# A change to a kernel

A Trainium2 kernel in Tile. Each change is traced through the code before it is run; then its result is given, and at the end why.

## The inputs

From the reference program:

~~~python
D_MODEL = 2048
BATCH = 1
SEQ = 256
DEPTH = 1
RET_H = 4
RET_DK = 256
RET_DV = 256
RET_W = RET_H * RET_DK
HG_H = 8
HG_DK = 128
HG_DV = 128
HG_W = HG_H * HG_DK
CHUNK = 128
IN_SIZES = [RET_W] * 4 + [HG_W] * 4 + [D_MODEL] * 2
IN_COLS = sum(IN_SIZES)
D_FF = 5632
CONV_W = 3
ROPE_BASE = 10000.0
NORM_EPS = 1e-6
HEAD_EPS = 1e-5
kernel_name = "hybrid_retention_hgrn2_convffn_adaln"
_drawn_inputs = setup_inputs
def setup_inputs(seed: int = 0) -> dict:
    key = jax.random.key(seed)
    ks = jax.random.split(key, 20)
    f32 = jnp.float32
    L = DEPTH
    nrm = lambda k, shape, scale: jax.random.normal(k, shape, f32) * scale
    x = nrm(ks[0], (BATCH, SEQ, D_MODEL), 1.0)
    c = nrm(ks[1], (BATCH, D_MODEL), 1.0)
    offset = jax.random.randint(ks[2], (BATCH, 1), 0, 1024, dtype=jnp.int32)
    positions = offset + jnp.arange(SEQ, dtype=jnp.int32)[None, :]
    return {
        "x": x,
        "c": c,
        "positions": positions,
        "w_ada": nrm(ks[3], (L, D_MODEL, 6 * D_MODEL), D_MODEL ** -0.5),
        "b_ada": nrm(ks[4], (L, 6 * D_MODEL), 0.01),
        "g_norm1": 1.0 + nrm(ks[5], (L, D_MODEL), 0.01),
        "w_in": nrm(ks[6], (L, D_MODEL, IN_COLS), D_MODEL ** -0.5),
        "w_ret_o": nrm(ks[7], (L, RET_H * RET_DV, D_MODEL), (RET_H * RET_DV) ** -0.5),
        "w_hg_o": nrm(ks[8], (L, HG_H * HG_DV, D_MODEL), (HG_H * HG_DV) ** -0.5),
        "w_out": nrm(ks[9], (L, D_MODEL, D_MODEL), D_MODEL ** -0.5),
        "hg_lb": nrm(ks[10], (L + 1, HG_W), 1.0),
        "g_norm2": 1.0 + nrm(ks[11], (L, D_MODEL), 0.01),
        "w_up": nrm(ks[12], (L, D_MODEL, 2 * D_FF), D_MODEL ** -0.5),
        "conv_w": nrm(ks[13], (L, CONV_W, 2 * D_FF), CONV_W ** -0.5),
        "conv_b": nrm(ks[14], (L, 2 * D_FF), 0.01),
        "w_down": nrm(ks[15], (L, D_FF, D_MODEL), D_FF ** -0.5),
        "g_final": 1.0 + nrm(ks[16], (D_MODEL,), 0.01),
    }
def setup_inputs(seed=0):
    import zlib
    import numpy as np
    out = dict(_drawn_inputs(seed))
    spreads = {}
    factors = {'b_ada': 3.334,
     'g_norm1': 8.0,
     'hg_lb': 3.11,
     'g_norm2': 8.0,
     'conv_b': 8.0,
     'g_final': 5.79}
    for name, (base, spread) in spreads.items():
        noise = np.random.default_rng([zlib.crc32(name.encode()), seed]).standard_normal(out[name].shape)
        drawn = base * np.exp(spread * noise) if base else spread * noise
        out[name] = __import__('jax').numpy.asarray(drawn.astype(out[name].dtype))
    for name, factor in factors.items():
        out[name] = (out[name] * factor).astype(out[name].dtype)
    return out
~~~

## The kernel

This version passes the check below. Parts that the changes do not touch are left out, as marked.

~~~python
import math
from collections import deque
from contextlib import ExitStack
from itertools import chain
import numpy as np
import concourse.bass as bass
import concourse.tile as tile
from concourse import mybir
from concourse._compat import with_exitstack
F32 = mybir.dt.float32
F32R = mybir.dt.float32r
BF16 = mybir.dt.bfloat16
I32 = mybir.dt.int32
AF = mybir.ActivationFunctionType
ALU = mybir.AluOpType
P = 128
D = 2048
T = 256
NT = T // P
KT = D // P
RH, RD = 4, 256
HH, HD = 8, 128
W1 = 1024
FF = 5632
FT = FF // P
G = 512
NORM_EPS = 1e-6
HEAD_EPS = 1e-5
FIRST = 4
RESIDENT = 2
ADA_EVERY = 11
LAG = 1
NOSYNC = mybir.DependencyInfo(mybir.DependencyClass.NoSync, mybir.DependencyReason.DATA)
SMALL = 70
C_RQ, C_RK, C_RV, C_RG, C_HQ, C_HF, C_HI, C_HG = (i * W1 for i in range(8))
C_GA, C_GB = 8 * W1, 8 * W1 + D
ATT = (C_HF, C_HF + G, C_HQ, C_HQ + G, C_HI, C_HI + G, C_RQ, C_RQ + G, C_RK, C_RK + G, C_RV, C_RV + G)
ROWS = (C_HI, C_HI + G, C_RV, C_RV + G)
GW = 2 * G
LEVELS = (64, 32, 16, 8, 4, 2, 1)
TWO_PI = 2.0 * math.pi
def _two_pi_parts():
    a = np.float32(6.28125)
    b = np.float32(round((TWO_PI - float(a)) * 2**18) / 2**18)
    c = np.float32(TWO_PI - float(a) - float(b))
    return float(a), float(b), float(c)
class Kernel:
    def __init__(self, ctx, tc, a):
        self.tc, self.nc, self.a = tc, tc.nc, a
        self.consts = ctx.enter_context(tc.tile_pool(name="consts", bufs=1))
        self.wp = ctx.enter_context(tc.tile_pool(name="wp", bufs=1))
        self.sb = ctx.enter_context(tc.tile_pool(name="sb", bufs=1))
        self.ps = ctx.enter_context(tc.tile_pool(name="ps", bufs=1, space=bass.MemoryType.PSUM))
        self.dram = ctx.enter_context(tc.tile_pool(name="dram", bufs=1, space=bass.MemoryType.DRAM))
        self.back = [deque(), deque()]
        self.rate = [0.0, 0.0]
        self.credit = [0.0, 0.0]
        self.n = 0
        self.ordered = True
    def blk(self, shape, dtype=F32, name="b"):
        self.n += 1
        return self.sb.tile(shape, dtype, name=f"{name}_{self.n}", tag="k4", bufs=27)
    def s2(self, shape, dtype=F32, name="m"):
        self.n += 1
        return self.sb.tile(shape, dtype, name=f"{name}_{self.n}", tag="k2", bufs=5)
    def s1(self, shape, dtype=F32, name="h"):
        self.n += 1
        return self.sb.tile(shape, dtype, name=f"{name}_{self.n}", tag="k1", bufs=7)
    def small(self, shape, dtype=F32, name="s", bufs=3):
        self.n += 1
        return self.sb.tile(shape, dtype, name=f"{name}_{self.n}", tag=name, bufs=bufs)
    def pg(self):
        self.n += 1
        t = self.ps.tile([P, 2, G], F32, name=f"pg_{self.n}", tag="pg", bufs=2)
        return [t[:, 0, :], t[:, 1, :], t]
    def po(self):
        self.n += 1
        return self.ps.tile([P, G], F32, name=f"po_{self.n}", tag="po", bufs=4)
    def po2(self):
        return [self.po(), self.po(), None]
    def parts(self, ps, rows):
        w = 1 if rows else 2
        if ps[2] is not None:
            z = ps[2]
            return [(slice(0, 2 * w), z if rows else z.rearrange("p u (j t) -> p (u j) t", j=2))]
        return [(slice(u * w, (u + 1) * w), ps[u].rearrange("p (j t) -> p j t", j=w)) for u in range(2)]
    def start(self, gen, q=0):
        self.back[q].append(gen)
        return gen
    def pace(self, q, us, steps):
        self.rate[q] = us / steps
        self.credit[q] = 0.0
    def turn(self, q):
        try:
            return next(self.back[q][0])
        except StopIteration:
            self.back[q].popleft()
            return 0.0
    def pump(self, part=1.0):
        for q in (1, 0):
            if not self.back[q]:
                self.credit[q] = 0.0
                continue
            self.credit[q] += self.rate[q] * part
            while self.back[q] and self.credit[q] > 0:
                us = self.turn(q)
                if us is None:
                    self.credit[q] = 0.0
                else:
                    self.credit[q] -= us
    def pin(self, ins):
        if self.ordered:
            self.tc.keep_in_program_order(ins)
        return ins
    def finish(self, *gens):
        for q in (1, 0):
            while any(g is b for b in self.back[q] for g in gens):
                self.turn(q)
    def load(self, src, m, w):
        self.n += 1
        raw = self.wp.tile([P, m, w], F32, name=f"raw_{self.n}", tag="raw", bufs=12)
        self.pin(self.nc.sync.dma_start(out=raw, in_=src))
        return raw
    def upper(self, src, m, w, gain=None):
        raw = self.load(src, m, w)
        if gain is not None:
            self.pin(self.nc.vector.tensor_tensor(raw, raw, gain[:, None, :].to_broadcast([P, m, w]), ALU.mult))
        self.n += 1
        wh = self.wp.tile([P, m, w], F32R, name=f"wh_{self.n}", tag="wh", bufs=4)
        wl = self.wp.tile([P, m, w], F32R, name=f"wl_{self.n}", tag="wl", bufs=4)
        self.pin(self.nc.scalar.activation(wh, raw, AF.Copy))
        return raw, wh, wl
    def rest(self, parts):
        raw, wh, wl = parts
        self.last = self.nc.vector.tensor_tensor(wl, raw, wh.bitcast(F32), ALU.subtract)
        self.pin(self.last)
        return wh, wl
    def pieces(self, src, kts, gain=None):
        uppers = []
        for k in range(0, kts, 2):
            m = min(2, kts - k)
            while len(uppers) <= k // 2 + (gain is not None) and 2 * len(uppers) < kts:
                at = 2 * len(uppers)
                z = min(2, kts - at)
                uppers.append(self.upper(src[:, at : at + z, :], z, G, gain))
            wh, wl = self.rest(uppers[k // 2])
            uppers[k // 2] = None
            yield [(k + j, wh[:, j, :], wl[:, j, :]) for j in range(m)]
    def mm_rows(self, ps, act, wh, wl, first, last, tiles=range(NT)):
        nc = self.nc
        for t in tiles:
            hi = act[:, t * P : (t + 1) * P]
            lo = act[:, T + t * P : T + (t + 1) * P]
            nc.tensor.matmul(ps[t], lhsT=hi, rhs=wh, start=first, stop=False)
            nc.tensor.matmul(ps[t], lhsT=hi, rhs=wl, start=False, stop=False)
            nc.tensor.matmul(ps[t], lhsT=lo, rhs=wh, start=False, stop=last)
    def mm_cols(self, ps, act, wh, wl, first, last):
        nc = self.nc
        hi, lo = act[:, :T], act[:, T:]
        for j in range(4):
            cs = slice(j * P, (j + 1) * P)
            opens = first and j % 2 == 0
            out = ps[j // 2][:, j % 2 * T : (j % 2 + 1) * T]
            nc.tensor.matmul(out, lhsT=wh[:, cs], rhs=hi, start=opens, stop=False, skip_group_check=True)
            nc.tensor.matmul(out, lhsT=wh[:, cs], rhs=lo, start=False, stop=False, skip_group_check=True)
            nc.tensor.matmul(out, lhsT=wl[:, cs], rhs=hi, start=False, stop=last, skip_group_check=True)
    def products(self, mm, ps, src, act, k0, kts, hold=0, first=True, last=True, gain=None):
        held = []
        for step in self.pieces(src[:, k0 : k0 + kts, :], kts, gain):
            for kt, wh, wl in step:
                if kt >= kts - hold:
                    held.append((kt, wh, wl))
                else:
                    mm(ps, act(k0 + kt), wh, wl, first and kt == 0, last and kt == kts - 1)
            self.pump(len(step) / 2)
        for t in range(NT if held else 0):
            for kt, wh, wl in held:
                mm(ps, act(k0 + kt), wh, wl, kt == 0, kt == kts - 1, [t])
        return ps
    def rows(self, src, act, k0=0, kts=KT, ps=None):
        return self.parts(self.products(self.mm_rows, ps or self.pg(), src, act, k0, kts), True)
    def put_split(self, dst, src):
        nc = self.nc
        nc.scalar.activation(dst[:, :, :T], src, AF.Copy)
        nc.vector.tensor_tensor(dst[:, :, T:], src, dst[:, :, :T].bitcast(F32), ALU.subtract)
    def constants(self):
        nc, a, c = self.nc, self.a, self.consts
        self.ones = c.tile([P, P], F32, name="ones")
        nc.vector.memset(self.ones, 1.0)
        self.eps1 = c.tile([P, 1], F32, name="eps1")
        nc.vector.memset(self.eps1, NORM_EPS)
        self.eps2 = c.tile([P, 1], F32, name="eps2")
        nc.vector.memset(self.eps2, HEAD_EPS)
        self.halfpi = c.tile([P, 1], F32, name="halfpi")
        nc.vector.memset(self.halfpi, math.pi / 2)
        self.silu = []
        self.sc = c.tile([P, D + 1], F32, name="sc")
        nc.vector.memset(self.sc[:, D:], 1.0)
        rows = [self.blk([1, GW], name="crow") for _ in range(2)]
        for u, row in enumerate(rows):
            nc.scalar.dma_start(out=row, in_=a["c"][:, u * GW : (u + 1) * GW])
        self.small_loads(nc.scalar, ("ident", "gn1"))
        for u in range(4):
            at = slice(u * G, (u + 1) * G)
            ps = self.po()
            nc.tensor.matmul(ps, lhsT=self.ones[0:1, :], rhs=rows[u // 2][:, u % 2 * G : (u % 2 + 1) * G], start=True, stop=True)
            self.silu.append((self.sc[:, at], ps))
    def small_loads(self, engine, names):
        for name in names:
            ap = self.a[name]
            t = self.consts.tile(list(ap.shape), ap.dtype, name=name)
            self.tc.keep_in_program_order(engine.dma_start(out=t, in_=ap))
            setattr(self, name, t)
    def rstd(self, ss, n, eps, cols, name="rs"):
        nc = self.nc
        r = self.small([P, cols], name=name)
        nc.scalar.activation(r, ss, AF.Sqrt, bias=eps, scale=1.0 / n)
        nc.vector.reciprocal(r, r)
        return r
    def load_x(self):
        out = [self.blk([P, 4, T], name="xT") for _ in range(4)]
        for i, z in enumerate(out):
            self.pin(self.nc.sync.dma_start(out=z, in_=self.a["xT"][:, 4 * i : 4 * i + 4, :]))
        return out
    def load_rows(self, j):
        z = self.blk([P, NT, G], name="xr")
        self.nc.sync.dma_start(out=z, in_=self.a["xR"][:, :, j * G : (j + 1) * G])
        return z
    def token_rstd(self, parts):
        nc = self.nc
        ps = self.po()[:, :NT]
        for i, z in enumerate(parts):
            for t in range(NT):
                nc.tensor.matmul(
                    ps[:, t : t + 1],
                    lhsT=z[:, t * P : (t + 1) * P],
                    rhs=self.ones[:, 0:1],
                    start=i == t == 0,
                    stop=i == len(parts) - 1,
                    skip_group_check=True,
                )
        q = self.small([P, NT], name="rq")
        nc.scalar.activation(q, ps, AF.Sqrt, bias=self.eps1, scale=1.0 / D)
        self.pin(nc.vector.reciprocal(q, q))
        ps = self.po()[:, :T]
        for t in range(NT):
            nc.tensor.matmul(ps[:, t * P : (t + 1) * P], lhsT=q[:, t : t + 1].to_broadcast([P, P]), rhs=self.ident, start=True, stop=True)
        return ps
    def sqrt_table(self):
        z = self.small([P, 1], name="warm")
        self.tc.keep_in_program_order(self.nc.scalar.activation(z, self.eps1, AF.Sqrt))
    def norm_x(self):
# ... lines 253 to 269 left out
        return parts
    def modulated(self, dst, x, k, sc, sh):
        act = self.nc.scalar.activation
        h = self.s1([P, T], name="h")
        self.pin(act(dst[:, :T], x, AF.Identity, bias=sh[:, k : k + 1], scale=sc[:, k : k + 1]))
        if k == 0:
            self.pin(self.nc.vector.tensor_scalar(h, x, sc[:, k : k + 1], sh[:, k : k + 1], ALU.mult, ALU.add))
        else:
            self.pin(act(h, x, AF.Identity, bias=sh[:, k : k + 1], scale=sc[:, k : k + 1]))
        self.pin(self.nc.vector.tensor_tensor(dst[:, T:], h, dst[:, :T].bitcast(F32), ALU.subtract))
    def turn_rows(self, ps, x, k, diag, t):
        for i in range(2):
            cols = slice((k + i) % 4 * P, ((k + i) % 4 + 1) * P)
            at = slice((NT * i + t) * P, (NT * i + t + 1) * P)
            self.pin(self.nc.tensor.matmul(ps[:, at], lhsT=x[k // 4][:, t, cols], rhs=diag[:, t, :], start=True, stop=True))
    def scaled(self, x, rs):
        z = self.s2([P, NT, 2 * P], name="xs")
        self.pin(self.nc.scalar.activation(z[:, 0, :], x[:, 0, :], AF.Copy, scale=rs[0]))
        self.pin(self.nc.vector.tensor_scalar(z[:, 1, :], x[:, 1, :], rs[1], None, ALU.mult))
        return z
    def turn_scaled(self, ps, z):
        for t in range(NT):
            for i in range(2):
                at = slice((NT * i + t) * P, (NT * i + t + 1) * P)
                self.pin(self.nc.tensor.transpose(ps[:, at], z[:, t, i * P : (i + 1) * P], self.ident))
    def modulated_half(self, ps, k, sc, sh, t):
        z = ps.rearrange("p (j t) -> p j t", j=2)
        h = self.s1([P, 2, P], name="hh")
        for i in range(2):
            j = k + i
            src = z[:, i, t * P : (t + 1) * P]
            if i == 1 and k + t == 0:
                self.pin(self.nc.vector.tensor_scalar(h[:, i, :], src, sc[:, j : j + 1], sh[:, j : j + 1], ALU.mult, ALU.add))
            else:
                self.pin(self.nc.scalar.activation(h[:, i, :], src, AF.Identity, bias=sh[:, j : j + 1], scale=sc[:, j : j + 1]))
        return h
    def split_half(self, dst, h, t, apart=False):
        nc = self.nc
        for i in (slice(0, 1), slice(1, 2)) if apart else (slice(0, 2),):
            hi, lo = [dst[:, i, u * T + t * P : u * T + (t + 1) * P] for u in range(2)]
            self.pin(nc.vector.tensor_copy(hi, h[:, i, :]))
            self.pin(nc.vector.tensor_tensor(lo, h[:, i, :], hi.bitcast(F32), ALU.subtract))
    def modulated2(self, dst, ps, k, sc, sh):
        nc = self.nc
        z = ps.rearrange("p (j t) -> p j t", j=2)
        hs = [self.s1([P, T], name="h") for _ in range(2)]
        for i, h in enumerate(hs):
            j = k + i
            self.pin(nc.scalar.activation(h, z[:, i, :], AF.Identity, bias=sh[:, j : j + 1], scale=sc[:, j : j + 1]))
        for i, h in enumerate(hs):
            self.pin(nc.vector.tensor_copy(dst[:, i, :T], h))
            self.pin(nc.vector.tensor_tensor(dst[:, i, T:], h, dst[:, i, :T].bitcast(F32), ALU.subtract))
    def times(self, k, n, r):
        x = self.xT[k // 4][:, k % 4 : k % 4 + n, :]
        ins = self.nc.vector.tensor_tensor(x, x, r[:, None, :].to_broadcast([P, n, T]), ALU.mult)
        self.pin(ins)
        return ins
    def ada_dot(self, src):
        nc = self.nc
        part = self.small([P, 2], name="dot", bufs=6)
        for u, w in enumerate((GW, D + 1 - GW)):
            raw = self.load(src[:, u * GW : u * GW + w], 1, w)
            dot = self.pin(nc.vector.scalar_tensor_tensor(raw[:, 0, :], raw[:, 0, :], 1.0, self.sc[:, u * GW : u * GW + w], ALU.mult, ALU.mult, accum_out=part[:, u : u + 1]))
            if not self.ordered:
                self.tc.add_manual_dep(dot.ins, self.last.ins.name, NOSYNC, reason="behind the weights traced ahead of it")
            yield 1.15
        return part
    def scale_shift(self, name, k, sc, sh, gn):
        act = self.nc.scalar.activation
        kk = slice(k, k + 1)
        part = yield from self.ada_dot(self.a[name][k, 0])
        self.pin(act(sc[:, kk], part[:, 0:1], AF.Identity, bias=part[:, 1:2]))
        self.pin(act(sc[:, kk], gn[:, kk], AF.Identity, bias=gn[:, kk], scale=sc[:, kk]))
        part = yield from self.ada_dot(self.a[name][k, 1])
        self.pin(act(sh[:, kk], part[:, 0:1], AF.Identity, bias=part[:, 1:2]))
    def gate_cols(self, name):
        gate = self.consts.tile([P, KT], F32, name=name)
        for k in range(KT):
            kk = slice(k, k + 1)
            part = yield from self.ada_dot(self.a[name][k])
            self.nc.scalar.activation(gate[:, kk], part[:, 0:1], AF.Identity, bias=part[:, 1:2])
        self.gate[name] = gate
    def gate_row(self, name):
        ps = self.po()[:KT, :P]
        self.nc.tensor.transpose(ps, self.gate[name], self.ident)
        piece = self.s1([KT, P], name="gr")
        self.nc.scalar.activation(piece, ps, AF.Copy)
        row = self.dram.tile([1, D], F32, name=f"{name}_row")
        self.nc.sync.dma_start(out=row.rearrange("o (k p) -> k (o p)", p=P), in_=piece)
        self.gate[name] = row
    def row(self, src, j, name):
        g = self.s2([P, G], name=name)
        self.nc.sync.dma_start(out=g, in_=src[:, j * G : (j + 1) * G].to_broadcast([P, G]))
        return g
    def ada2(self):
        for k in range(KT):
            yield from self.scale_shift("ada2", k, self.sc2, self.sh2, self.gn2)
    def trig(self):
        nc, c = self.nc, self.consts
        self.cos = c.tile([P, T], F32, name="cos")
        self.sin = c.tile([P, T], F32, name="sin")
# ... lines 371 to 376 left out
        magic = 12582912.0
        nc.vector.tensor_scalar(n, ang, 1.0 / TWO_PI, magic, ALU.mult, ALU.add)
        nc.vector.tensor_scalar(n, n, magic, None, ALU.subtract)
        yield 1.0
        for part in _two_pi_parts():
            nc.vector.scalar_tensor_tensor(ang, n, -part, ang, ALU.mult, ALU.add)
        nc.vector.tensor_scalar(ang, ang, 3.1415925, -3.1415925, ALU.min, ALU.max)
        nc.scalar.activation(n, ang, AF.Abs)
        nc.scalar.activation(self.sin, ang, AF.Sin)
        nc.scalar.activation(self.cos, n, AF.Sin, bias=self.halfpi, scale=-1.0)
        yield 1.3
    def lower_bound(self):
        nc, c = self.nc, self.consts
        self.lb = c.tile([P, HH], F32, name="lb")
        self.lb1 = c.tile([P, HH], F32, name="lb1")
# ... lines 392 to 396 left out
        nc.scalar.activation(e, e, AF.Exp)
        nc.vector.tensor_tensor(m, e[:, 0, :], e[:, 1, :], ALU.add)
        nc.vector.reciprocal(m, m)
        nc.vector.tensor_tensor(self.lb, e[:, 0, :], m, ALU.mult)
        nc.vector.tensor_scalar(self.lb1, self.lb, -1.0, 1.0, ALU.mult, ALU.add)
        yield 1.0
    def to_T(self, src, b):
        ps = self.po()
        for j in range(2):
            for t in range(NT):
                self.nc.tensor.transpose(ps[:, (2 * j + t) * P : (2 * j + t + 1) * P], src[:, t, (b + j) * P : (b + j + 1) * P], self.ident)
        return ps.rearrange("p (j t) -> p j t", j=2)
    def masked(self, at, lev, n, ps):
        shape = [P, 8, 4, 16 // n, n]
        dst = at.rearrange("p h (c z b u n) -> p (h c) z b u n", c=2, z=4, u=2, n=n)[:, :, :, :, 1, :]
        msk = self.lmask[:, lev, :].rearrange("p (z b n) -> p z b n", z=4, n=n)[:, None].to_broadcast(shape)
        src = ps.rearrange("p j (b n) -> p j b n", n=n)[:, :, None].to_broadcast(shape)
        self.nc.vector.copy_predicated(dst, msk, src)
    def hgrn(self, hb, hf, hq, v, gates):
        nc = self.nc
        f = self.blk([P, 4, T], name="f")
        k = self.blk([P, 4, T], name="k")
        b = self.blk([P, 4, T], name="b")
        nc.scalar.activation(f, hf, AF.Sigmoid)
        yield 3.0
        for h in range(4):
            g = slice(4 * hb + h, 4 * hb + h + 1)
            nc.scalar.activation(f[:, h, :], f[:, h, :], AF.Identity, bias=self.lb[:, g], scale=self.lb1[:, g])
            if h % 2:
                yield 1.0
        nc.scalar.activation(k, f, AF.Identity, bias=self.ones[:, 0:1], scale=-1.0)
        yield 1.0
        nc.vector.tensor_scalar(f, f, 2.0**-116, None, ALU.max)
        nc.scalar.activation(f, f, AF.Sqrt)
        yield 3.3
        nc.scalar.activation(f, f, AF.Ln)
        yield 3.3
        for h in range(4):
            for c in range(2):
                x = slice(c * P, (c + 1) * P)
                nc.vector.tensor_tensor_scan(b[:, h, x], self.ones, f[:, h, x], 0.0, ALU.mult, ALU.add)
            yield 0.7
        f = None
        q = self.blk([P, 4, T], name="q")
        nc.scalar.activation(q, hq, AF.Silu)
        yield 2.0
        at = self.blk([P, 4, T], name="at")
        nc.gpsimd.memset(at, 0.0)
        ke = self.s2([P, 4, P], name="ke")
        qe = self.s2([P, 4, P], name="qe")
        nc.scalar.activation(qe, b[:, :, P:], AF.Exp, scale=2.0)
        nc.vector.tensor_tensor(qe, qe, q[:, :, P:], ALU.mult)
        nc.vector.tensor_tensor(ke, b[:, :, P - 1 : P].to_broadcast([P, 4, P]), b[:, :, :P], ALU.subtract)
        nc.scalar.activation(ke, ke, AF.Exp, scale=2.0)
        nc.vector.tensor_tensor(ke, ke, k[:, :, :P], ALU.mult)
        yield 1.8
        ps = self.po()
        for h in range(4):
            nc.tensor.matmul(ps[:, h * P : (h + 1) * P], lhsT=ke[:, h, :], rhs=qe[:, h, :], start=True, stop=True)
        a01 = self.s2([P, 4, P], name="a01")
        nc.scalar.activation(a01, ps.rearrange("p (h t) -> p h t", h=4), AF.Copy)
        ps = self.po()
        for j in range(8):
            c, h = j // 4, j % 4
            for z in range(c * P, (c + 1) * P, 32):
                nc.tensor.matmul(ps[z % P : z % P + 32, j * 32 : (j + 1) * 32], lhsT=k[:, h, z : z + 32], rhs=q[:, h, z : z + 32], start=True, stop=True)
        for c in range(2):
            dst = at[:, :, c * P : (c + 1) * P].rearrange("p h (z x) -> p h z x", x=32)
            msk = self.ident.bitcast(I32).rearrange("p (z x) -> p z x", x=32)[:, None].to_broadcast([P, 4, 4, 32])
            src = ps[:, 4 * c * 32 : 4 * (c + 1) * 32].rearrange("p (h x) -> p h x", h=4)[:, :, None, :].to_broadcast([P, 4, 4, 32])
            nc.vector.copy_predicated(dst, msk, src)
            yield 0.7
        kt = self.blk([P, 4, T], name="kt")
        nc.gpsimd.memset(kt, 0.0)
        for lev, n in enumerate(LEVELS[:-2]):
            def halves(z):
                return z.rearrange("p h (b n) -> p (h b) n", n=2 * n)
            bb, qq, kk, kd = halves(b), halves(q), halves(k), halves(kt)
            e = halves(self.blk([P, 4, T], name="e"))
            nc.vector.tensor_tensor(e, bb, bb[:, :, n - 1 : n].to_broadcast([P, 2 * T // n, 2 * n]), ALU.subtract)
            eq = self.s2([P, 2 * T], name="eq")
# ... lines 478 to 485 left out
            for h in range(4):
                for c in range(2):
                    j = 2 * h + c
                    if n >= 32:
                        for z in range(0, P, 2 * n):
                            cols = slice(j * 64 + z // 2, j * 64 + z // 2 + n)
                            at_z = z + c * n
                            nc.tensor.matmul(ps[at_z : at_z + n, h * n : (h + 1) * n], lhsT=kt[:, h, c * P + z : c * P + z + n], rhs=eq[:, cols], start=True, stop=True)
                        continue
                    for z in range(0, P, 32):
                        q16 = slice(j * 64 + z // 2, j * 64 + z // 2 + 16)
                        nc.tensor.matmul(ps[z : z + 32, j * 16 : (j + 1) * 16], lhsT=kt[:, h, c * P + z : c * P + z + 32], rhs=eq[:, q16], start=True, stop=True)
            if n >= 32:
                for z in range(0, P, 2 * n):
                    for c in range(2):
                        dst = at[z : z + n, :, c * P + z + n : c * P + z + 2 * n]
                        src = ps[z + c * n : z + (c + 1) * n, : 4 * n]
                        nc.scalar.activation(dst, src.rearrange("p (h t) -> p h t", h=4), AF.Copy)
                yield 0.1
                continue
            self.masked(at, lev, n, ps[:, : 8 * 16].rearrange("p (j x) -> p j x", j=8))
            yield 0.7
        def fours(z):
            return z.rearrange("p h (c b n) -> p (h c) b n", c=2, n=4)
        bb, qq, kk, kd = fours(b), fours(q), fours(k), fours(kt)
        e = fours(self.blk([P, 4, T], name="e"))
        nc.vector.tensor_tensor(e, bb, bb[:, :, :, 1:2].to_broadcast([P, 8, 32, 4]), ALU.subtract)
        eq = self.blk([P, 8, P], name="eq2")
        eqv = eq.rearrange("p j (l b n) -> p j l b n", l=2, n=2)
        nc.scalar.activation(eqv[:, :, 0], e[:, :, :, 2:], AF.Exp, scale=2.0)
# ... lines 516 to 519 left out
        nc.scalar.activation(e3, e3, AF.Exp, scale=2.0)
        nc.scalar.activation(eqv[:, :, 1, :, 0], qq[:, :, :, 1], AF.Copy)
        nc.scalar.activation(kd[:, :, :, 2], kk[:, :, :, 2], AF.Copy)
        nc.vector.tensor_tensor(eqv[:, :, 0], eqv[:, :, 0], qq[:, :, :, 2:], ALU.mult)
        nc.vector.tensor_tensor(kd[:, :, :, :2], e[:, :, :, :2], kk[:, :, :, :2], ALU.mult)
        yield 1.5
        nc.vector.tensor_tensor(eqv[:, :, 1, :, 1], e3, qq[:, :, :, 3], ALU.mult)
        ps = self.po()
# ... lines 528 to 563 left out
    def rope(self, src):
        nc = self.nc
        tmp = self.blk([P, 4, T], name="rtmp")
        cos, sin = (z[:, None, :].to_broadcast([P, 4, T]) for z in (self.cos, self.sin))
        nc.vector.tensor_tensor(tmp, src, sin, ALU.mult)
        yield 1.1
        nc.vector.tensor_tensor(src, src, cos, ALU.mult)
        yield 1.1
        s, t = (z.rearrange("p (h u) t -> p h u t", u=2) for z in (src, tmp))
        nc.vector.tensor_tensor(s[:, :, 0, :], s[:, :, 0, :], t[:, :, 1, :], ALU.subtract)
        nc.vector.tensor_tensor(s[:, :, 1, :], s[:, :, 1, :], t[:, :, 0, :], ALU.add)
        yield 1.2
    def retention(self, hb, rq, rk, v, gates):
        nc = self.nc
        yield from self.rope(rq)
# ... lines 579 to 615 left out
    def gated(self, o, gate):
        if gate is not None:
            self.nc.vector.tensor_tensor(o, o, gate, ALU.mult)
            yield 1.1
        out = []
        for b in range(0, 4, 2):
            og = self.blk([P, 2, 2 * T], F32R, name="og")
            self.put_split(og, self.to_T(o, b))
            out.append(og)
            yield 0.8
        return out
    def run(self):
# ... lines 628 to 632 left out
        s1 = c.tile([P, KT], F32, name="s1")
        t1 = c.tile([P, KT], F32, name="t1")
        self.sc2 = c.tile([P, KT], F32, name="sc2")
        self.sh2 = c.tile([P, KT], F32, name="sh2")
        self.oh, self.orr = [None, None], [None, None]
        hT = [None] * 8
        def act(k):
            return hT[k // 2][:, k % 2, :]
        def ada1(k):
            if k > 0 and k % 2 == 0:
                ins = self.times(k, 2, rx_sb)
                self.tc.add_manual_dep(ins.ins, self.last.ins.name, NOSYNC, reason="behind the weights traced ahead of it")
            yield from self.scale_shift("ada1", k, s1, t1, self.gn1)
            if k % 2 == 0:
                hT[k // 2] = self.blk([P, 2, 2 * T], F32R, name="hT")
            self.modulated(act(k), self.xT[k // 4][:, k % 4, :], k, s1, t1)
            yield 0.7
        accs = [self.blk([P, NT, G] if c0 in ROWS else [P, 4, T], name="p") for c0 in ATT]
        done = [0] * len(ATT)
        mms = [self.mm_rows if c0 in ROWS else self.mm_cols for c0 in ATT]
        def take(g, ps, fresh):
            for at, z in self.parts(ps, ATT[g] in ROWS):
                dst = accs[g][:, at, :]
                if fresh:
                    nc.scalar.activation(dst, z, AF.Copy)
                else:
                    nc.vector.tensor_tensor(dst, dst, z, ALU.add)
        ada = [ada1(k) for k in range(KT)]
        for _ in range(3):
            next(ada[0])
        rx = self.token_rstd(parts)
        rx_sb = c.tile([P, T], F32, name="rx_sb")
        ps = [self.po2(), self.po2(), self.pg(), self.pg()][:FIRST]
        for k in range(2):
            for i in range(4 if k else 1):
                if k and i == 1:
                    self.times(k, 1, rx)
                next(ada[k])
# ... lines 671 to 674 left out
            rests = [self.rest(z) for z in uppers[:ahead]]
            for _ in ada[k]:
                pass
            for g in range(FIRST):
                if g >= ahead:
                    rests.append(self.rest(uppers[g] if g < len(uppers) else self.upper(a["wa"][g][:, k : k + 1, :], 1, G)))
                wh, wl = rests[g]
                if k == g == 0:
                    self.pin(nc.scalar.activation(rx_sb, rx, AF.Copy))
                mms[g](ps[g], act(k), wh[:, 0, :], wl[:, 0, :], k == 0, k == 1 and g >= RESIDENT)
        for _ in range(2):
            next(ada[2])
        self.ordered = False
        for gen in ada[2:]:
            self.start(gen, 1)
        for g in range(FIRST):
            done[g] = 2
            if g >= RESIDENT:
                take(g, ps[g], True)
        self.pace(1, 4, ADA_EVERY / 2)
        self.pace(0, 3.5, 24)
        work = 2 * FIRST
        g = FIRST
        att, gates = [], []
        small = False
        while min(done) < KT:
            if work > SMALL and not small:
                small = True
                self.small_loads(nc.sync, ("freq", "lbT", "lmask"))
                self.start(self.trig())
                self.start(self.lower_bound())
            have = min(KT, 2 + int((work - LAG) / ADA_EVERY))
            m = have - done[g]
            if m > 0:
                self.finish(*ada[:have])
                if g < RESIDENT:
                    self.products(mms[g], ps[g], a["wa"][g], act, done[g], m, first=False, last=have == KT)
                    if have == KT:
                        take(g, ps[g], True)
                else:
                    take(g, self.products(mms[g], self.pg(), a["wa"][g], act, done[g], m), done[g] == 0)
                done[g] = have
                work += m
                for hb in range(2):
                    for kind, first in ((self.hgrn, 0), (self.retention, 6)):
                        gs = [first + hb, first + 2 + hb, first + 4 + hb]
                        if g in gs and min(done[i] for i in gs) == KT:
                            self.pace(0, 14.0, 24)
                            att.append(self.start(kind(hb, *(accs[i] for i in gs), gates)))
            else:
                work += 0.5
            g = (g + 1) % len(ATT)
            if have == KT and done[0] < KT:
                g = min(i for i in range(len(ATT)) if done[i] < KT)
        self.xT = None
        del accs
        self.small_loads(nc.sync, ("gn2", "convw"))
        g1 = self.start(self.gate_cols("gate1"), 1)
        ada2 = self.start(self.ada2(), 1)
        self.pace(0, 143.0, 88)
        self.pace(1, 68.0, 96)
        sgb, sga = [], []
        for j in range(4):
            ps = self.rows(a["wb"][j], act)
            gt = self.blk([P, NT, G], name="gt")
            for at, z in ps:
                nc.scalar.activation(gt[:, at, :], z, AF.Silu)
            gates.append(gt)
        og = [[], []]
        def gating(i):
            for hb in range(2):
                og[i] += yield from self.gated((self.oh, self.orr)[i][hb], gates[2 + hb] if i else None)
        att.append(self.start(gating(0)))
        att.append(self.start(gating(1)))
        for j in range(8):
            gt = self.blk([P, NT, G], name="gt")
            for at, z in self.rows(a["wab"][j], act):
                nc.scalar.activation(gt[:, at, :], z, AF.Sigmoid)
            (sgb if j < 4 else sga).append(gt)
        hT = None
        self.finish(*att)
        self.pace(1, 44.0, 60)
        for j in range(4):
            for at, z in self.rows(a["whg"][j], lambda k: og[0][k // 2][:, k % 2, :], 0, 8):
                nc.vector.tensor_tensor(sgb[j][:, at, :], sgb[j][:, at, :], z, ALU.mult)
        og[0] = None
        mT = []
        def merged(m):
            yield 0.8
            for b in range(0, 4, 2):
                z = self.blk([P, 2, 2 * T], F32R, name="mT")
                self.put_split(z, self.to_T(m, b))
                mT.append(z)
                yield 0.8
        self.pace(0, 10.0, 16)
        merges = []
        for j in range(4):
            for at, z in self.rows(a["wret"][j], lambda k: og[1][k // 2][:, k % 2, :], 0, 8):
                nc.vector.tensor_tensor(sga[j][:, at, :], sga[j][:, at, :], z, ALU.mult)
            nc.vector.tensor_tensor(sga[j], sga[j], sgb[j], ALU.add)
            merges.append(self.start(merged(sga[j])))
        og = sga = sgb = None
        self.finish(g1)
# ... lines 778 to 781 left out
        def actm(k):
            if k // 2 >= len(mT):
                self.finish(*merges)
            return mT[k // 2][:, k % 2, :]
        ss = self.small([P, NT, 4], name="ss", bufs=2)
        for j in range(4):
            last = j == 3
            x1.append(self.load_rows(j))
            if not last:
                g = self.row(self.gate["gate1"], j, "g1")
            if j == 2:
                g3 = self.row(self.gate["gate1"], 3, "g1")
            elif last:
                g = g3
            ps = self.products(self.mm_rows, self.po2() if last else self.pg(), a["wout"][j], actm, 0, KT, hold=4 * last, gain=g if last else None)
            if last:
                g = None
                self.finish(ada2)
                up = self.pieces(a["wup"][0], KT)
                up = chain([next(up), next(up)], up)
                self.ordered = True
            if last:
                break
            for t in range(NT):
                self.residual(x1[j], ps, g, ss, j, t)
            if j == 2:
                part = self.row_part(ss)
        mT = None
        diag = self.s1([P, NT, P], name="diag")
        rs, turned, scaled = [], [], []
        h2T = [self.blk([P, 2, 2 * T], F32R, name="h2T") for _ in range(2)]
        begun = [next(up), next(up)]
        pu = self.pg()[:2] + self.pg()[:2]
        def half(j, t):
            return self.modulated_half(turned[j], 2 * j, self.sc2, self.sh2, t)
        def wide(j, t):
            for kt, wh, wl in begun[j]:
                self.up_wide(pu, h2T[j][:, kt % 2, :], wh, t, kt == t == 0)
        for t in range(NT):
            self.residual(x1[3], ps, g, None, 3, t)
            if t == 1:
# ... lines 823 to 843 left out
        def act2(k):
            while len(h2T) < KT // 2 and 2 * len(h2T) <= k + 4:
                j = len(h2T)
                while len(scaled) < min(j + 2 + (j == 2), KT // 2):
                    i = len(scaled)
                    scaled.append(None if i < len(turned) else self.scaled(x1[i // 2][:, :, i % 2 * 2 * P : (i % 2 + 1) * 2 * P], rs))
                if j >= len(turned):
                    turned.append(self.po())
                    self.turn_scaled(turned[j], scaled[j])
                h2T.append(self.blk([P, 2, 2 * T], F32R, name="h2T"))
                self.modulated2(h2T[j], turned[j], 2 * j, self.sc2, self.sh2)
            return h2T[k // 2][:, k % 2, :]
# ... lines 856 to 869 left out
    def residual(self, x, ps, g, ss, j, t):
        nc = self.nc
        z = ps[t]
        if g is not None:
            z = self.s2([P, G], name="gp")
            self.pin(nc.vector.tensor_tensor(z, ps[t], g, ALU.mult))
        self.pin(nc.vector.tensor_tensor(x[:, t, :], x[:, t, :], z, ALU.add))
        if ss is not None:
            self.square(x, ss, j, t)
    def square(self, x, ss, j, t):
        sq = self.s1([P, G], BF16, name="sq1")
        self.pin(self.nc.scalar.activation(sq, x[:, t, :], AF.Square, accum_out=ss[:, t, j : j + 1]))
    def row_part(self, ss):
        nc = self.nc
        part = self.small([P, NT], name="part", bufs=2)
        nc.vector.tensor_tensor(part, ss[:, :, 0], ss[:, :, 1], ALU.add)
        nc.vector.tensor_tensor(part, part, ss[:, :, 2], ALU.add)
        nc.vector.tensor_scalar(part, part, 1.0 / D, NORM_EPS, ALU.mult, ALU.add)
        return part
    def row_rstd(self, ss, part, t):
        r = self.small([P, 1], name="rr")
        self.pin(self.nc.scalar.activation(r, ss[:, t, 3:4], AF.Sqrt, bias=part[:, t : t + 1], scale=1.0 / D))
        self.pin(self.nc.vector.reciprocal(r, r))
        return r
    def up_wide(self, ps, act, wh, t, opens):
        rhs = act.rearrange("p (u t) -> p u t", u=2)[:, :, t * P : (t + 1) * P]
        for j in range(4):
            out = ps[j].rearrange("p (u t) -> p u t", u=2)[:, :, t * P : (t + 1) * P]
            self.pin(self.nc.tensor.matmul(out, lhsT=wh[:, j * P : (j + 1) * P], rhs=rhs, start=opens, stop=False, skip_group_check=True))
    def up_narrow(self, ps, act, wl):
        for j in range(4):
            self.pin(self.nc.tensor.matmul(ps[j][:, :T], lhsT=wl[:, j * P : (j + 1) * P], rhs=act[:, :T], start=False, stop=False, skip_group_check=True))
    def up_group(self, i, act2, gT, pieces, begun=None):
        nc = self.nc
        if begun:
# ... lines 905 to 909 left out
        for step in pieces:
# ... lines 911 to 937 left out
    def down(self, gT, x1, g2):
        nc, a = self.nc, self.a
        gs = []
        sqs = []
        def act(kt):
            if kt == 2 * len(gs):
                z = self.blk([P, 2, 2 * T], F32R, name="gs")
                self.put_split(z, gT[kt // 4][:, kt % 4 : kt % 4 + 2, :])
                gs.append(z)
            return gs[kt // 2][:, kt % 2, :]
        self.finish(g2)
        self.gate_row("gate2")
        self.sqrt_table()
        ss = self.small([P, NT, 4], name="ss", bufs=2)
        for j in range(4):
            last = j == 3
            if not last:
                g = self.row(self.gate["gate2"], j, "g2")
            if j == 2:
                g3 = self.row(self.gate["gate2"], 3, "g2")
            elif last:
                g = g3
            f = self.row(a["gf"], j, "gf")
            ps = self.products(self.mm_rows, (self.pg, self.po2)[j % 2](), a["wdown"][j], act, 0, FT, hold=8 * last, gain=g if last else None)
            if last:
                g = None
            if j == 0:
                gT = None
            if last:
                self.ordered = True
            for t in range(NT):
                self.residual(x1[j], ps, g, ss, j, t)
                if last:
                    y = self.s2([P, G], name="y")
                    self.pin(nc.vector.tensor_tensor(y, x1[j][:, t, :], f, ALU.mult))
# ... lines 973 to 977 left out
    def finished(self, x, r, t):
        nc = self.nc
        for j in (0, 1, 2, 3):
            z = x[j]
            if j == 1:
                self.pin(nc.scalar.activation(z, z, AF.Copy, scale=r))
            else:
                self.pin(nc.vector.tensor_scalar(z, z, r, None, ALU.mult))
            queue = nc.scalar if j % 2 else nc.sync
            self.pin(queue.dma_start(out=self.a["out"][:, t, j * G : (j + 1) * G], in_=z))
@with_exitstack
def layer_kernel(ctx: ExitStack, tc: tile.TileContext, aps):
    Kernel(ctx, tc, aps).run()
def _pack(w):
    k, n = w.shape
    return np.ascontiguousarray(w.reshape(k // P, P, n).transpose(1, 0, 2))
def _groups(w, starts):
    return np.stack([_pack(w[:, s : s + G]) for s in starts])
def _tables():
    t = np.arange(P)
    lmask = np.zeros((P, len(LEVELS), 64), np.int32)
    for i, n in enumerate(LEVELS):
        cols = t.reshape(-1, 2, n)[:, 1, :].reshape(-1)
# ... lines 1001 to 1003 left out
    tok = np.arange(T)
    diff = (tok[None, :] - tok[:, None]).astype(np.float64)
    full = np.where(diff >= 0, np.exp(np.maximum(diff, 0)[None] * log_g[:, None, None]), 0.0) * RD**-0.5
    decay = np.concatenate([full[:, :P, :], full[:, P:, P:]], axis=2).transpose(1, 0, 2)
    freq = np.float32(10000.0) ** (-np.arange(0, RD, 2, dtype=np.float32) / np.float32(RD))
    return {
        "lmask": lmask,
        "ident": np.eye(P, dtype=np.float32),
        "decay": np.ascontiguousarray(decay, dtype=np.float32),
        "freq": np.ascontiguousarray(freq.astype(np.float32).reshape(P, 1)),
    }
def _arrays(x, c, positions, w_ada, b_ada, g_norm1, w_in, w_ret_o, w_hg_o, w_out, hg_lb, g_norm2, w_up, conv_w, conv_b, w_down, g_final):
    cols = lambda v: np.ascontiguousarray(v.reshape(-1, P).T)
    wada, win, wup = w_ada[0], w_in[0], w_up[0]
    out = {
        "xT": _pack(np.ascontiguousarray(x[0].T)),
        "c": c.reshape(1, D),
        "pos": positions.reshape(1, T),
        "gn1": cols(g_norm1[0]),
        "gn2": cols(g_norm2[0]),
        "lbT": np.ascontiguousarray(hg_lb.reshape(2, HH, P).transpose(2, 0, 1)),
        "convw": np.ascontiguousarray(np.concatenate([conv_w[0], conv_b], axis=0).reshape(4, 2 * FT, P).transpose(2, 0, 1)),
        "gf": g_final.reshape(1, D),
        "xR": np.ascontiguousarray(x[0].reshape(NT, P, D).transpose(1, 0, 2)),
        "wb": _groups(win, [C_HG, C_HG + G, C_RG, C_RG + G]),
        "wab": _groups(win, [z + j * G for z in (C_GB, C_GA) for j in range(4)]),
        "whg": _groups(w_hg_o[0], [j * G for j in range(4)]),
        "wret": _groups(w_ret_o[0], [j * G for j in range(4)]),
        "wout": _groups(w_out[0], [j * G for j in range(4)]),
        "wdown": _groups(w_down[0], [j * G for j in range(4)]),
        "wup": np.stack([_pack(np.concatenate([wup[:, 2 * i * P : 2 * (i + 1) * P], wup[:, FF + 2 * i * P : FF + 2 * (i + 1) * P]], axis=1)) for i in range(FT // 2)]),
    }
    out["wa"] = _groups(win, ATT)
    adaT = np.concatenate([wada.T, b_ada[0][:, None]], axis=1).reshape(6, KT, P, D + 1)
    out["ada1"] = np.ascontiguousarray(adaT[[1, 0]].transpose(1, 0, 2, 3))
    out["ada2"] = np.ascontiguousarray(adaT[[4, 3]].transpose(1, 0, 2, 3))
    out["gate1"] = adaT[2]
    out["gate2"] = adaT[5]
    out.update(_tables())
    return out
def build(shapes):
    import concourse.bacc as bacc
    nc = bacc.Bacc("TRN2", target_bir_lowering=False, num_devices=1, dynamic_dma_scratch_size=1024)
    aps = {}
    for name, (shape, dtype) in shapes.items():
        aps[name] = nc.dram_tensor(f"in_{name}", shape, mybir.dt.from_np(np.dtype(dtype)), kind="ExternalInput").ap()
    aps["out"] = nc.dram_tensor("out_0", (P, NT, D), F32, kind="ExternalOutput").ap()
    with tile.TileContext(nc) as tc:
        layer_kernel(tc, aps)
    return nc
def kernel(**inputs):
    from concourse.bass_utils import run_bass_kernel_spmd
    arrays = _arrays(**{k: np.asarray(v) for k, v in inputs.items()})
    nc = build({k: (v.shape, v.dtype) for k, v in arrays.items()})
    r = run_bass_kernel_spmd(nc, [{f"in_{k}": v for k, v in arrays.items()}], core_ids=[0])
    return np.ascontiguousarray(np.asarray(r.results[0]["out_0"]).transpose(1, 0, 2)).reshape(1, T, D)
~~~

## The check

Each version is built for the chip and then run in the instruction-level simulator with its race detector on. The run must end, and the outputs must be finite and agree with the reference within bounds. A version can fail by a data race, a semaphore race, a deadlock, NaN or inf, wrong values, a read of memory that it has not written, or a refusal by the build. The simulator fills memory that was never written with NaN and refuses most reads of bytes that still belong to an earlier tile. Tile gives a tile its slot at its first write; tiles of one tag take their slots in the order in which the code first writes them, while other ready work may be reordered; a deadlock over slots is found when the kernel is built.

## Change 1, to the kernel above

~~~diff
--- before.py
+++ after.py
@@ -34,8 +34,10 @@
 SMALL = 70
 C_RQ, C_RK, C_RV, C_RG, C_HQ, C_HF, C_HI, C_HG = (i * W1 for i in range(8))
 C_GA, C_GB = 8 * W1, 8 * W1 + D
-ATT = (C_HF, C_HF + G, C_HQ, C_HQ + G, C_HI, C_HI + G, C_RQ, C_RQ + G, C_RK, C_RK + G, C_RV, C_RV + G)
-ROWS = (C_HI, C_HI + G, C_RV, C_RV + G)
+GATES = (C_HG, C_HG + G, C_RG, C_RG + G)
+ATT = (C_HF, C_HF + G, C_HQ, C_HQ + G, C_HI, C_HI + G, *GATES, C_RV, C_RV + G)
+ROWS = (C_HI, C_HI + G, *GATES, C_RV, C_RV + G)
+KEYS = (C_RQ, C_RK, C_RQ + G, C_RK + G)
 GW = 2 * G
 LEVELS = (64, 32, 16, 8, 4, 2, 1)
 TWO_PI = 2.0 * math.pi
@@ -164,6 +166,29 @@
             nc.tensor.matmul(out, lhsT=wh[:, cs], rhs=hi, start=opens, stop=False, skip_group_check=True)
             nc.tensor.matmul(out, lhsT=wh[:, cs], rhs=lo, start=False, stop=False, skip_group_check=True)
             nc.tensor.matmul(out, lhsT=wl[:, cs], rhs=hi, start=False, stop=last, skip_group_check=True)
+    def mm_wide(self, ps, act, wh, wl, first, last, pair):
+        nc = self.nc
+        cs = [slice(z * P, (z + 1) * P) for z in (pair, pair + 1)]
+        for z in range(2):
+            nc.tensor.matmul(ps[pair + z], lhsT=wh[:, cs[z]], rhs=act, start=first, stop=False)
+        for z in range(2):
+            nc.tensor.matmul(ps[pair + z][:, :T], lhsT=wl[:, cs[z]], rhs=act[:, :T], start=False, stop=last)
+    def wide_group(self, src, act):
+        nc = self.nc
+        pgs = [self.pg(), self.pg()]
+        ps = pgs[0][:2] + pgs[1][:2]
+        for step in self.pieces(src, KT):
+            for pair in (0, 2):
+                for kt, wh, wl in step:
+                    self.mm_wide(ps, act(kt), wh, wl, kt == 0, kt == KT - 1, pair)
+            self.pump(len(step) / 2)
+        out = self.blk([P, 4, T], name="p")
+        for pair in (0, 2):
+            dst = out[:, pair : pair + 2, :]
+            z = pgs[pair // 2][2]
+            nc.scalar.activation(dst, z[:, :, T:], AF.Copy)
+            nc.vector.tensor_tensor(dst, dst, z[:, :, :T], ALU.add)
+        return out
     def products(self, mm, ps, src, act, k0, kts, hold=0, first=True, last=True, gain=None):
         held = []
         for step in self.pieces(src[:, k0 : k0 + kts, :], kts, gain):
@@ -696,6 +721,9 @@
         work = 2 * FIRST
         g = FIRST
         att, gates = [], []
+        def begin(kind, hb, *ins):
+            self.pace(0, 14.0, 24)
+            att.append(self.start(kind(hb, *ins, gates)))
         small = False
         while min(done) < KT:
             if work > SMALL and not small:
@@ -716,17 +744,19 @@
                 done[g] = have
                 work += m
                 for hb in range(2):
-                    for kind, first in ((self.hgrn, 0), (self.retention, 6)):
-                        gs = [first + hb, first + 2 + hb, first + 4 + hb]
-                        if g in gs and min(done[i] for i in gs) == KT:
-                            self.pace(0, 14.0, 24)
-                            att.append(self.start(kind(hb, *(accs[i] for i in gs), gates)))
+                    gs = [hb, 2 + hb, 4 + hb]
+                    if g in gs and min(done[i] for i in gs) == KT:
+                        begin(self.hgrn, hb, *(accs[i] for i in gs))
             else:
                 work += 0.5
             g = (g + 1) % len(ATT)
             if have == KT and done[0] < KT:
                 g = min(i for i in range(len(ATT)) if done[i] < KT)
         self.xT = None
+        for gt in accs[6:10]:
+            nc.scalar.activation(gt, gt, AF.Silu)
+            gates.append(gt)
+        v = accs[10:]
         del accs
         self.small_loads(nc.sync, ("gn2", "convw"))
         g1 = self.start(self.gate_cols("gate1"), 1)
@@ -734,12 +764,10 @@
         self.pace(0, 143.0, 88)
         self.pace(1, 68.0, 96)
         sgb, sga = [], []
-        for j in range(4):
-            ps = self.rows(a["wb"][j], act)
-            gt = self.blk([P, NT, G], name="gt")
-            for at, z in ps:
-                nc.scalar.activation(gt[:, at, :], z, AF.Silu)
-            gates.append(gt)
+        for hb in range(2):
+            q, k = [self.wide_group(a["wk"][2 * hb + i], act) for i in range(2)]
+            begin(self.retention, hb, q, k, v[hb])
+        del v, q, k
         og = [[], []]
         def gating(i):
             for hb in range(2):
@@ -1025,7 +1053,7 @@
         "convw": np.ascontiguousarray(np.concatenate([conv_w[0], conv_b], axis=0).reshape(4, 2 * FT, P).transpose(2, 0, 1)),
         "gf": g_final.reshape(1, D),
         "xR": np.ascontiguousarray(x[0].reshape(NT, P, D).transpose(1, 0, 2)),
-        "wb": _groups(win, [C_HG, C_HG + G, C_RG, C_RG + G]),
+        "wk": _groups(win, KEYS),
         "wab": _groups(win, [z + j * G for z in (C_GB, C_GA) for j in range(4)]),
         "whg": _groups(w_hg_o[0], [j * G for j in range(4)]),
         "wret": _groups(w_ret_o[0], [j * G for j in range(4)]),
~~~

### Trace

1. The diff, in order.
   - Constants: `ATT` keeps 12 entries, with entries 6-9 now `GATES` and 10-11 `C_RV`. `ROWS` gains the gates, and `KEYS` lists RQ, RK, RQ+G, RK+G.
   - `mm_wide` and `wide_group`: two `pg` tiles (four PSUM banks), `raw`/`wh`/`wl` through `pieces`, and one `blk` (tag `k4`, 27 slots) per call.
   - `begin`: wraps `self.pace(0, 14.0, 24)` and the start of an attention generator.
   - Main loop: starts only `hgrn`.
   - After the loop: Silu in place on `accs[6:10]`, and `v = accs[10:]`.
   - The `wb` loop becomes four `wide_group` calls with `begin(self.retention, ...)`.
   - Host: `wk` replaces `wb`.

2. Do the indices match their weights? `wa` is packed from the new `ATT`, so groups 6-9 are HG, HG+G, RG, RG+G, in the order that the old `wb` filled `gates`. `gs = [hb, 2 + hb, 4 + hb]` still picks HF, HQ, HI. `wk[2 * hb + i]` gives RQ, RK for hb=0 and RQ+G, RK+G for hb=1. `v[hb]` is RV+hb*G. All agree. Lines left out might name `wb`; none printed does.

3. Is the wide product right? `act(kt)` is [128, 512], hi then lo. `ps[pair + z]` is one 2 KiB bank.
   - At kt=0, `start=True` covers the whole bank: columns 0-255 take wh·hi and 256-511 take wh·lo. `wl` times hi then adds onto 0-255 with `start=False`, where the written bits are set.
   - At kt=7 everything accumulates.
   - At kt=15 the last `wl` matmul carries `stop`.
   - The evacuation is `nc.scalar.activation(dst, z[:, :, T:], AF.Copy)`, then an add of `z[:, :, :T]`. Shapes are [128, 2, 256] on both sides, with one PSUM input for the vector engine, as the Trainium skill's PSUM page demands.
   - The sum holds the same three terms as `mm_cols`, and chunk order 0..3 fits `out[:, pair : pair + 2, :]`.

4. `mm_wide` omits `skip_group_check=True`, and its `stop` names only half the bank. Each bank has one `start`, at kt=0, and no second group opens in it. The bits therefore behave as wanted on the chip. How the group check judges the half `stop` is not in the printed lines. That stays a small residual risk.

5. PSUM slots: `pgs` takes both `pg` slots. Every earlier `pg` tile has its last reader in a `take` traced before. The second call reuses the slots after the first call's evacuation, also traced before. The list `ps` in `run` still names old tiles, but the main loop already reuses `pg` with that list alive. No block here.

6. In-place Silu: `gt` is `accs[6..9]`, first written by `take(..., fresh)` and complete once `min(done) == KT`. The bytes are written before they are read, and ScalarE may read and write SBUF. Closed by the loop condition.

7. Does the pacing still hold? `self.pace(0, 143.0, 88)` comes before the new loop and sets rate 143/88 = 1.625 per pump. Next, `begin(self.retention, 0, ...)` runs `self.pace(0, 14.0, 24)`, and the rate drops to 0.583. Before the change `begin`'s pace was used only inside the main loop, so 1.625 then ruled all twelve groups (4 `wb`, 8 `wab`). Now, with 8 pumps per group:
   - wide calls 1-2: 16 × 1.625 = 26 units;
   - wide calls 3-4: 16 × 0.583 = 9.3 units;
   - eight `wab` groups: 64 × 0.583 = 37 units.

   That totals about 72 units, against 96 × 1.625 = 156 before. The next `pace(0, ...)` is far below, after `self.finish(*att)`. About half of the work that the 143 was set for is thus traced after the `wab` loop.

8. Does the delay only cost time? The generators free `k4` slots, and `gt = self.blk(...)` in `wab` takes eight, kept in `sgb`/`sga` until after `self.finish(*att)`. First writes of one tag go in code order, so a `gt` written while 27 older tiles still have later-traced accesses waits on instructions behind it.

9. Count of `k4` tiles with later uses, starting at the wide calls. hT is 8, gates 4, retention v 2, and hgrn(1) inputs 3. hgrn(0) in its late levels holds v, b, k, q, at, kt, e, and near the end eq2, so 7 or 8. The base is 17, plus those. Calls 1-2 add q and k: 19 + 7 or 8 = 26 or 27, which still fits. The old version carried the same totals here, because its six retention accumulators and later gates stand against today's gates and later q, k. Up to this point pressure is unchanged.

10. Calls 3-4 add two more: 21 + 7 or 8 = 28 or 29 if hgrn(0) is still in its late levels. Its printed yields sum to about 24 units, and lines 478-485 and 528-563, which are left out, carry more. By the end of call 4 queue 0 has had about 35 units plus a few from the main loop. Whether hgrn(0) is over by then cannot be fixed exactly.

11. Suppose it is over. The live set at the start of `wab` is hT 8, gates 2 to 4, v 2, q/k 4, `oh` 1, and hgrn(1) with its inputs 3: 20 to 22. At j=6 seven `gt` tiles stand with hT still read by group 7: 8 + 7 + 2 + 4 + 1 + at least 2 gates = 24, before hgrn(1)'s v and its six or seven temporaries. That gives about 31 against 27. Even a short hgrn(1), finished by then, leaves 25 (two `oh`) plus retention's `rtmp` and its left-out tiles, at the limit.

12. Does anything drain queue 0 sooner? `self.finish(*ada[...])` works on queue 1 only. `pump` advances queue 0 only while its credit is above zero. `self.finish(*att)` stands after the eighth `gt`. Nothing else releases the slots earlier. The `gt` write would wait for a slot whose last reader comes behind copies and matmuls that need that `gt` or the `pg` it evacuates: a cycle.

13. Weighing: the arithmetic, weights and PSUM bits hold, and the group check is a minor doubt. The leading fault is the rate reset in `begin`, which moves the attention work behind the `wab` tiles and overfills the 27 `k4` slots. The forecast is a slot deadlock found at the build. The uncertainty is the left-out yields and releases.

Verdict before the run: it deadlocks (chance of passing: 17 in 100).

### Result

The version deadlocked.

~~~text
DeadlockException: Deadlock detected!
Tile kt_700_4833 (needed by I-4834, InstMemset from kernel.py::495) is waiting for a slot of tag 'k4' of pool 'sb' (bufs=27); all of that tag's slots are held by at_676_4660, b_583_4035, gt_575_4008, gt_604_4184, gt_629_4354, gt_655_4529, hT_127_691, hT_176_1017, hT_222_1331, hT_267_1658, hT_308_1926, hT_351_2260, hT_45_186, hT_80_413, k_582_4034, oh_551_3841, p_21_134, p_23_136, p_24_137, p_25_138, p_26_139, p_27_140, p_470_3145, p_511_3514, p_539_3760, p_574_4003, q_666_4595.
Tile pg_749_5177 (needed by I-5184, InstMatmult from kernel.py::156) is waiting for a slot of tag 'pg' of pool 'ps' (bufs=2); all of that tag's slots are held by pg_685_4710, pg_720_4946.
Tile wh_764_5268 (needed by I-5270, InstActivation from kernel.py::133) is waiting for a slot of tag 'wh' of pool 'wp' (bufs=4); all of that tag's slots are held by wh_751_5180, wh_755_5203, wh_759_5227, wh_762_5250.
Tile raw_793_5497 (needed by I-5498, InstDMACopy from kernel.py::124) is waiting for a slot of tag 'raw' of pool 'wp' (bufs=12); all of that tag's slots are held by raw_763_5266, raw_766_5286, raw_768_5323, raw_772_5346, raw_774_5364, raw_775_5367, raw_778_5388, raw_781_5396, raw_783_5414, raw_785_5432, raw_787_5469, raw_790_5489.
If the tiles on a line above must be live at the same time, raise bufs= for their tag or give some of them another tag.
  line 1085, in kernel: nc = build({k: (v.shape, v.dtype) for k, v in arrays.items()})
  line 1079, in build: with tile.TileContext(nc) as tc:
~~~

## Trying a fix

Steps 7 to 12 found this fault. The 27 `k4` holders include eight `hT`, four `gt`, four wide products and `oh_551`; hgrn(1) is stopped at `kt_700`. The later `pg_749`, `wh_764` and `raw_793` waits follow from it. Pacing must accompany only the loop's starts, leaving 143/88 in force afterwards.

~~~diff
--- before.py
+++ after.py
@@ -723,5 +723,4 @@
         att, gates = [], []
         def begin(kind, hb, *ins):
-            self.pace(0, 14.0, 24)
             att.append(self.start(kind(hb, *ins, gates)))
         small = False
@@ -747,4 +746,5 @@
                     gs = [hb, 2 + hb, 4 + hb]
                     if g in gs and min(done[i] for i in gs) == KT:
+                        self.pace(0, 14.0, 24)
                         begin(self.hgrn, hb, *(accs[i] for i in gs))
             else:
~~~

The 32 wide pumps and 64 `wab` pumps now all carry 1.625 units, 156 in all, so hgrn(1) and the retentions release their `k4` tiles among the eight `gt` tiles, as in the passing kernel. Four q and k products stand where four gates stood, so the count should stay within 27. The left-out generator lines leave the margin uncertain, and the half-bank `stop` in `mm_wide` has not yet been run. Passing is likelier than not. Chance of passing: 75 in 100.

The patched version passed the check.

The pass confirms that restoring the 143/88 rate cures the slot deadlock, with no order added and the wide groups kept; that version was not run on a chip. It also settles for the check the half-bank `stop` in `mm_wide`. It proves no live count below 27 and no moment of release: the forecast's "release their `k4` tiles among the eight `gt` tiles" rested on left-out generator lines. The two hunks form one move of the pace call, and the patch gives up nothing of the change.

## Why change 1 failed

The deciding rule comes from the account of Tile under "The check": a tag's first writes go in code order, so an unfinished generator's next `k4` tile holds back every `k4` tile traced after it. Before the change the pace of 14.0 was set only inside the main loop, and 143.0 over 88 replaced it before the tiles of `sgb` and `sga` were written. The patch restores that order.

On a chip. The build stops while the instructions are being ordered, so no program exists and nothing reaches a chip.

The trace in hindsight. Step 7 decided it, and its sums (26, 9.3, about 37, about 72 against 156) recount correctly; steps 8 and 11 carried it to the `k4` slots. Step 12 finds the cycle but does not name the tile at its head: the `k4` waiter reported is kt_700's memset, with four gt tiles already written, and the fifth gt, which the evacuation of pg_685 needs, must come behind it. Step 11's overfill at j=6, "about 31 against 27", comes later than the stop; its j=3 figures, 24 to 26 plus about two, were already there. Step 10 left open whether hgrn(0) was over; oh_551, numbered before p_574, shows it was likely at its end by call 4. Steps 9 to 11 rested partly on left-out hgrn lines. The group-check doubt of step 4 is settled for the simulator by the patched version, which keeps `mm_wide`.

To carry over. When a change starts background work through a helper that also sets a queue's rate, find which rate is then in force for the following loops. Recount the shared tag's live tiles at that rate, including the next tile the unfinished generator must write.
